# Two-layer trunk: gated feed-forwards, gated linear recurrence and attention

A Trainium2 kernel in raw Bass, and a series of changes to it. Each change is traced through the code, then its result is given.

Five engine programs run side by side and are ordered only by semaphores, whose wait values Python code works out while the kernel is built. SP streams weight chunks into four `raw` slots; ACT's `ring` writes the high half of each chunk to `whi`, and PE multiplies high and low halves into the eight banks of `ps`, three matmuls per product. The recurrent part has 16 gate blocks of 88 rows: blocks 0 to 10 sit in rows 0 to 87 of the 11 tiles, while blocks 11 to 15 lie spread over the remaining 40 rows and are moved by SP through `block_u` and `block_gates`. PE counts each finished gate product on `for_act`, ACT reads it through a Sigmoid and counts on `gate_made`, and DVE multiplies `i_gate` into `u` in `u_gated`. PE reuses a bank after its `bank_read` count or, for gates, its `gate_made` count.

## The inputs

The reference program's inputs, by name, type and shape:

~~~text
x: float32 [1, 512, 1024]
norm_ffn1: float32 [2, 1024]
ffn1_w_gate: float32 [2, 1024, 2816]
ffn1_w_up: float32 [2, 1024, 2816]
ffn1_w_down: float32 [2, 2816, 1024]
norm_mix: float32 [2, 1024]
w_in: float32 [2, 1024, 7936]
gate_bias: float32 [2, 2048]
conv_w: float32 [2, 4, 1408]
conv_b: float32 [2, 1408]
rg_w_a: float32 [2, 16, 88, 88]
rg_b_a: float32 [2, 1408]
rg_w_x: float32 [2, 16, 88, 88]
rg_b_x: float32 [2, 1408]
rg_lambda: float32 [2, 1408]
w_up_a: float32 [2, 1408, 1024]
q_gain: float32 [2, 64]
k_gain: float32 [2, 64]
rel_table: float32 [2, 16, 257]
w_up_b: float32 [2, 1024, 1024]
w_out: float32 [2, 1024, 1024]
norm_ffn2: float32 [2, 1024]
ffn2_w_gate: float32 [2, 1024, 2816]
ffn2_w_up: float32 [2, 1024, 2816]
ffn2_w_down: float32 [2, 2816, 1024]
~~~

## The kernel

This version passes the check below. Parts that the changes do not touch are left out, as marked.

~~~python
from contextlib import ExitStack
import numpy as np
import concourse.bass as bass
from concourse import mybir
F32, F32R = mybir.dt.float32, mybir.dt.float32r
ACT, ALU = mybir.ActivationFunctionType, mybir.AluOpType
P = 128
D, S, DEPTH = 1024, 512, 2
HEADS, HD, CHUNK = 16, 64, 64
REL_CLIP, CONV, LRU_C, EPS = 128, 4, 8.0, 1e-6
RNN = ((4 * D // 3 + P - 1) // P) * P
RB = RNN // 16
FF = ((8 * D // 3 + P - 1) // P) * P
KD, KR, KF, KS = D // P, RNN // P, FF // P, S // P
PAIR = 2 * P
TURNS = FF // PAIR
SLOTS, AHEAD = 4, 3
IDLE_TURNS = (16, 4)
CW = 4 * PAIR
XR0, YR0, Q0 = 0, RNN, 2 * RNN
K0, V0, G0 = Q0 + D, Q0 + 2 * D, Q0 + 3 * D
NB = RNN // RB
REST, MAIN = P - RB, KR
GROUPS = [[0, 1], [2, 3, 11], [4, 5, 12], [6, 7, 13], [8, 9, 10, 14, 15]]
GATED = [b for group in GROUPS for b in group]
HELD = 4
ORDER = np.concatenate([np.r_[t * RB:(t + 1) * RB, MAIN * RB + t * REST:MAIN * RB + (t + 1) * REST] for t in range(KR)])
def pieces(b):
    first, last = (b - MAIN) * RB, (b - MAIN + 1) * RB
    return [(t, RB + max(first - t * REST, 0), RB + min(last - t * REST, REST), max(t * REST - first, 0))
            for t in range(first // REST, (last - 1) // REST + 1)]
def rest_of(t):
    return [b for b in range(MAIN, NB) if any(p[0] == t for p in pieces(b))]
def moved(l, b, step):
    turn = (b - MAIN) % step
    return 16 * (sum(len(pieces(n)) for n in range(MAIN + turn, b + 1, step))
                 + l * sum(len(pieces(n)) for n in range(MAIN + turn, NB, step)))
def gates_through(l, b):
    return l * 2 * NB + 2 * (GATED.index(b) + 1)
G8 = [(0, 4), (4, 8)]
# ... lines 41 to 43 left out
UP_A = [G11A, G11A, G11B, G11B]
XR_CHUNKS = (KR // 2) * len(G8) + 1
FFN_CHUNKS = TURNS * 4 + (KD // 2) * len(G22)
MIX_CHUNKS = 2 * XR_CHUNKS + len(GROUPS) + sum(map(len, UP_A)) + 2 * KD + 2 * KD + KD + KD + KD
CHUNKS = 2 * FFN_CHUNKS + MIX_CHUNKS
BEFORE_ATTENTION = FFN_CHUNKS + MIX_CHUNKS - 3 * KD
PAR, NPAR = {}, 0
# ... lines 51 to 54 left out
RELW = 2 * REL_CLIP + 1
RELPAD = 3 * P - 1
RELROW = 5 * P
SCRATCH = 2048
LINE = 512
SMALL_END = 190
TURNED = [(0, KS * P, (0,)), (KS * P, KS * P, (1, 3)), (2 * KS * P, 2 * P, (2,))]
LATE, EARLY = (2, 3), (1, 0)
ENDS = [(0, KD // 2), (KD // 2, KD - 2), (KD - 2, KD - 1), (KD - 1, KD)]
BANDS_HELD = 3
HALF_LN2 = 0.5 * float(np.log(2.0))
TINY = 1e-37
PER_TURN = {"hi_made": 4, "lo_made": 4, "chunk_begun": 4, "for_dve": 4, "silu_made": 2, "to_split": 2,
            "split_hi": 2, "split_lo": 2,
            **{f"bank_read{b}": 1 for b in range(4)}, **{f"raw_loaded{s}": 16 for s in range(SLOTS)}}
class Count:
    def __init__(self, start):
        self.n, self.loops = start, {}
    def value(self):
        v = self.n
# ... lines 75 to 77 left out
class Counts:
# ... lines 79 to 82 left out
    def step(self, sem, by=1):
        self.all[self.names[id(sem)]].n += by
    def made(self, sem, by=1):
        self.step(sem, by)
        return by
    def now(self, sem, back=0):
        self.step(sem, -back)
        v = self.all[self.names[id(sem)]].value()
        self.step(sem, back)
        return v
    def next(self, sem, by=1):
        self.step(sem, by)
        return self.now(sem)
    def enter(self, kind, table, reg, first=0):
        self.open[kind] = (table, first, {n: c.n for n, c in self.all.items()})
        for n, c in self.all.items():
            c.loops[kind] = (reg, table.get(n, 0))
            c.n -= first * table.get(n, 0)
    def leave(self, kind, passes):
        table, first, before = self.open.pop(kind)
        for n, c in self.all.items():
# ... lines 104 to 108 left out
def trunk(nc, x_in, w_gate1, w_up1, w_down1, w_in, rg_band, w_up_a, w_up_b, w_out, w_gate2, w_up2, w_down2,
          params, rel_rev, first_gain, out):
    rel_rows = nc.dram_tensor("rel_rows", (DEPTH * HEADS, RELROW), F32)
    rel_band = nc.dram_tensor("rel_band", (DEPTH * HEADS, P, S), F32)
    ctx = ExitStack()
    with ctx:
        def sb(name, shape, dt=F32):
            return ctx.enter_context(nc.sbuf_tensor(name, shape, dt))
        def views(*parts):
            made = []
            with ExitStack() as scope:
                for n, (name, shape, dt) in enumerate(parts):
                    made.append(scope.enter_context(nc.sbuf_tensor(name, shape, dt)))
            return made
        def sem(name):
            return ctx.enter_context(nc.semaphore(name))
# ... lines 125 to 146 left out
        R = KR * S
# ... lines 148 to 158 left out
        TRI, N = P * (KS * (KS + 1) // 2), KD * S
# ... lines 160 to 172 left out
        ps = ctx.enter_context(nc.psum_tensor("ps", [P, 8, S], F32))
# ... lines 174 to 221 left out
        def end_block(n, c):
            if c == 0:
                return ps[:, n * KS // 2:(n + 1) * KS // 2, :]
            a, b = ENDS[c]
            return ps[:, 2 * (c - 1) + n, 0:KS // 2 * (b - a) * P].rearrange("p (t w) -> p t w", t=KS // 2)
        STARTS = {"lo_made": SLOTS}
        def counts(**starts):
            return Counts(counted, {**STARTS, **starts})
        def mix_bank(n):
            return 2 + n % 6
        def in_turn(*order):
            bank, n = {}, 2
            for kind, first, last in order:
                for t in range(first, last):
                    bank[kind, t] = mix_bank(n)
                    n += 1
            return bank
        BANK = in_turn(("xr", 0, 6), ("gate", 0, 4), ("xr", 6, 8), ("gate", 4, 10), ("xr", 8, 10), ("gate", 10, 16),
                       ("xr", 10, 11), ("gate", 16, 22), ("yr", 0, 2), ("gate", 22, 32), ("yr", 2, KR), ("g", 0, KD),
                       ("ua", 0, KD), ("qk", 0, 2 * KD))
        V_BANKS = [4, 5, 2, 3, 6, 4, 5, 7]
        UB_T, OUT_T = 0, KD
        TURN_BANK, OUT_BANK, GB_BANK = ((4, 5), (1, 3), (4, 5)), 6, 7
        def score_at(t, e, i):
            b = {3: 2 * e + 1, 2: 2 * e, 1: TURN_BANK[2][e] if t else 2 * e + 1, 0: 2 * e}[i]
            at = 3 * P if i == 0 and t else 0
            return b, slice(at, at + (i + 1) * P)
        block = ctx.enter_context(nc.Block())
        @block.sync
        def _(sp):
            C = counts(lo_made=0)
# ... lines 253 to 262 left out
            def pairs(w, kt, l, col, n_pairs, groups):
                v_ = rows(w, kt)
                for j in range(n_pairs):
                    for a, b in (groups[j] if isinstance(groups[0], list) else groups):
                        load(v_[:, bass.ds(l * kt + a, b - a), col + j * PAIR:col + (j + 1) * PAIR], (b - a, PAIR))
            def ffn(w_gate, w_up, w_down, l, behind_first=None):
                g_, u_ = rows(w_gate, KD), rows(w_up, KD)
                if behind_first:
                    for w in (g_, u_):
                        for a, b in G8:
                            load(w[:, bass.ds(l * KD + a, 4), 0:PAIR], (4, PAIR))
                            if w is g_ and a == 0:
                                behind_first()
                first = 1 if behind_first else 0
                with sp.Fori(first, TURNS) as i:
                    C.enter("turn", PER_TURN, i, first)
                    for w in (g_, u_):
                        for a, b in G8:
                            load(w[:, bass.ds(l * KD + a, 4), bass.ds(i * PAIR, PAIR)], (4, PAIR))
                    C.leave("turn", TURNS)
                pairs(w_down, KF, l, 0, KD // 2, G22)
            def u_moves(l, b):
                slot = (b - MAIN) % HELD
                sp.wait_ge(u_split, l * KR + pieces(b)[-1][0] + 1)
                if b - MAIN >= HELD:
                    sp.wait_ge(for_act, KD + gates_through(l, b - HELD))
                for t, first, last, to in pieces(b):
                    sp.dma_start(block_u[slot][to:to + last - first, :, :].bitcast(F32),
                                 u_parts[first:last, :, t, :].bitcast(F32)).then_inc(u_moved[slot], 16)
            def gates_move(l, b):
                sp.wait_ge(gate_made, gates_through(l, b))
                for t, first, last, to in pieces(b):
                    sp.dma_start(i_and_r[first:last, :, t, :],
                                 block_gates[(b - MAIN) % 2][to:to + last - first, :, :]
                                 ).then_inc(gates_moved[(b - MAIN) % 2], 16)
# ... lines 298 to 303 left out
            for l in range(DEPTH):
# ... lines 305 to 311 left out
                bands = rg_band.rearrange("l p n -> p l n")
                def gate_weights(n):
                    first = 2 * RB * sum(len(group) for group in GROUPS[:n])
                    last = first + 2 * RB * len(GROUPS[n])
                    load(bands[:, bass.ds(l, 1), first:last], (1, last - first), RB)
                def half_pair(base, j, g):
                    a, b = G8[g]
                    load(win[:, bass.ds(l * KD + a, b - a), base + j * PAIR:base + (j + 1) * PAIR], (b - a, PAIR))
                def last_tile(base):
                    load(win[:, bass.ds(l * KD, KD), base + (KR - 1) * P:base + KR * P], (KD, P))
                pairs(w_in, KD, l, XR0, 3, G8)
                gate_weights(0)
                pairs(w_in, KD, l, XR0 + 3 * PAIR, 1, G8)
                gate_weights(1)
                pairs(w_in, KD, l, XR0 + 4 * PAIR, 1, G8)
                gate_weights(2)
                last_tile(XR0)
                u_moves(l, 11)
                gate_weights(3)
                half_pair(YR0, 0, 0)
                u_moves(l, 12)
                half_pair(YR0, 0, 1)
                gates_move(l, 11)
                gate_weights(4)
                u_moves(l, 13)
                half_pair(YR0, 1, 0)
                half_pair(YR0, 1, 1)
                gates_move(l, 12)
                half_pair(YR0, 2, 0)
                u_moves(l, 14)
                half_pair(YR0, 2, 1)
                gates_move(l, 13)
                half_pair(YR0, 3, 0)
                u_moves(l, 15)
                half_pair(YR0, 3, 1)
                half_pair(YR0, 4, 0)
                gates_move(l, 14)
                gates_move(l, 15)
                half_pair(YR0, 4, 1)
                last_tile(YR0)
                pairs(w_in, KD, l, G0, KD // 2, G8)
                pairs(w_up_a, KR, l, 0, KD // 2, UP_A)
                pairs(w_in, KD, l, Q0, KD, G8)
                sp.wait_ge(band_masked, C.next(band_masked))
                sp.wait_ge(rel_stored, 32)
                def band_of(head):
                    n = head % BANDS_HELD
# ... lines 359 to 393 left out
        def _(pool):
            C = counts()
# ... lines 396 to 419 left out
        def _(act):
            C = counts()
            place = [0]
            def ring(n=1):
                for _ in range(n):
                    s = place[0] % SLOTS
                    place[0] += 1
                    act.wait_ge(chunk_begun, C.next(chunk_begun))
                    act.wait_ge(raw_loaded[s], C.next(raw_loaded[s], 16))
                    nc.scalar.activation(whi[:, s, :], raw[:, s, :], ACT.Copy).then_inc(hi_made, C.made(hi_made))
            def col(name, j=0):
                return par[:, PAR[name] + j:PAR[name] + j + 1]
            def hi_of(dst, src):
                act.wait_ge(to_split, C.next(to_split))
                nc.scalar.activation(dst, src, ACT.Copy).then_inc(split_hi, C.made(split_hi))
            def squared(t, src):
                act.wait_ge(square_used, C.next(square_used))
                nc.scalar.activation(square[:, t % 2, :], src, ACT.Square).then_inc(square_made, C.made(square_made))
            def summed(ahead):
                C.step(square_used, ahead)
                act.wait_ge(square_used, C.now(square_used))
                C.step(square_used, -ahead)
# ... lines 442 to 458 left out
            def ffn(gains, ends=False, first=None, behind=None, ahead=2):
                sum_high()
                ring(ahead)
                rstd_from(4)
                if first:
                    first()
                with act.Fori(0, TURNS) as i:
                    C.enter("turn", PER_TURN, i)
                    for m in range(2):
                        C.step(bank_read[m])
                        act.wait_ge(bank_read[m], C.now(bank_read[m]))
                        nc.scalar.activation(gate[:, m, :], gate[:, m, :], ACT.Silu
                                             ).then_inc(silu_made, C.made(silu_made))
                    ring(2)
                    for m in range(2):
                        C.step(bank_read[2 + m])
                        hi_of(act_hi[:, :, :].rearrange("p k s -> p (k s)")[:, bass.ds((i * 2 + m) * S, S)],
                              tmp[:, m, :])
                    ring(2)
                    C.leave("turn", TURNS)
                if behind:
                    behind()
                for j in range(KD // 2):
                    ring(len(G22) - (2 if j == 0 else 0) - (AHEAD if ends and j == KD // 2 - 1 else 0))
                    for t in (2 * j, 2 * j + 1):
                        if ends:
                            C.step(bank_read[4 + t % 4])
                        else:
                            renewed(t, 4 + t % 4, gains(t))
# ... lines 488 to 499 left out
            for t in range(KD):
                if t < KD // 2:
                    C.step(bank_read[t])
                else:
                    act.wait_ge(split_lo, t + 1)
                    nc.scalar.activation(x[:, t, :], ps[:, t, :], ACT.Copy
                                         ).then_inc(bank_read[t], C.made(bank_read[t]))
# ... lines 507 to 517 left out
            for l in range(DEPTH):
# ... lines 519 to 527 left out
                def conv_init(t):
                    act.wait_ge(xr_scaled, C.next(xr_scaled))
                    nc.scalar.activation(u[:, t, :], ps[:, BANK["xr", t], :], ACT.Identity,
                                         scale=col("conv_w", (CONV - 1) * KR + t), bias=col("conv_b", t)
                                         ).then_inc(conv_begun, C.made(conv_begun))
                def conv_hi(t):
                    C.step(bank_read[BANK["xr", t]])
                    act.wait_ge(bank_read[BANK["xr", t]], C.now(bank_read[BANK["xr", t]]))
                    nc.scalar.activation(u_hi[:, t, :], u[:, t, :], ACT.Copy).then_inc(split_hi, C.made(split_hi))
                def gates(*blocks):
                    for b in blocks:
                        n = b - MAIN
                        if n >= 0 and (l or n >= 2):
                            act.wait_ge(gates_moved[n % 2], moved(l, b, 2) - 16 * len(pieces(b)))
                        for g in range(2):
                            if n >= 0:
                                dst = block_gates[n % 2][0:RB, 1 - g, :]
                            else:
                                dst = (i_gate if g else r)[0:RB, b, :]
                            act.wait_ge(for_act, C.next(for_act))
                            nc.scalar.activation(dst, ps[0:RB, BANK["gate", 2 * GATED.index(b) + g], :],
                                                 ACT.Sigmoid, bias=col("b_x" if g else "b_a", b)[0:RB, :]
                                                 ).then_inc(gate_made, C.made(gate_made))
                def decayed(first, last):
                    for m in range(first, last):
                        act.wait_ge(gated, C.next(gated))
                        nc.scalar.activation(scan[:, m, :], r[:, m, :], ACT.Tanh, scale=decay[:, 0, m:m + 1]
                                             ).then_inc(tanh_made, C.made(tanh_made))
# ... lines 556 to 573 left out
                conv_init(5)
                ring()
                gates(0, 1)
                conv_hi(4)
                conv_hi(5)
                ring(2)
                act.wait_ge(decay_made, C.next(decay_made))
                conv_init(6)
                conv_init(7)
                ring()
                gates(2, 3, 11)
                conv_hi(6)
                conv_hi(7)
                ring(2)
                conv_init(8)
                conv_init(9)
                ring()
                gates(4, 5, 12)
                conv_hi(8)
                conv_hi(9)
                ring(2)
                conv_init(10)
                gates(6, 7)
                conv_hi(10)
                gates(13)
                ring()
                decayed(0, 2)
                ring()
                decayed(2, 4)
                ring()
                gates(8, 9, 10, 14, 15)
                ring()
                decayed(4, KR)
                act.preload_act_table_set("natural_log_exp_and_others")
                act.wait_ge(tanh_made, C.now(tanh_made))
                for m in range(KR + 2):
                    if m >= 2:
                        act.wait_ge(diff_made, C.next(diff_made))
                        nc.scalar.activation(scan[:, m - 2, :], scan[:, m - 2, :], ACT.Exp, scale=0.5, bias=HALF_LN2
                                             ).then_inc(drive_made, C.made(drive_made))
                    if m < KR:
                        nc.scalar.activation(gate[:, m % 2, :], scan[:, m, :], ACT.Ln, bias=1.0)
                        nc.scalar.activation(scan[:, m, :], scan[:, m, :], ACT.Ln, bias=TINY
                                             ).then_inc(logs_made, C.made(logs_made))
                        nc.scalar.activation(r[:, m, :], r[:, m, :], ACT.Exp, scale=decay[:, 1, m:m + 1])
                    if m % 2 and m <= KR:
                        ring()
                ring()
                for t in range(KR + 2):
                    if t < KR:
                        b = BANK["yr", t]
                        C.step(bank_read[b])
                        act.wait_ge(bank_read[b], C.now(bank_read[b]))
                        nc.scalar.activation(y[:, t, :], y[:, t, :], ACT.Gelu_apprx_tanh
                                             ).then_inc(gelu_made, C.made(gelu_made))
                    if t == KR:
                        act.preload_act_table_set("sigmoid_and_others")
                    if t >= 2:
                        hi_of(ya_hi[:, t - 2, :], tmp[:, t % 2, :])
                    if t in (1, 3, 5, 7, 9, 11):
                        ring()
                for t in range(KD):
                    if t % 2 == 0 and t:
                        ring()
                    b = BANK["g", t]
                    C.step(bank_read[b])
                    act.wait_ge(bank_read[b], C.now(bank_read[b]))
                    nc.scalar.activation(ya_out[:, t, :], ya_out[:, t, :], ACT.Sigmoid, bias=col("gate", t)
                                         ).then_inc(ga_act, C.made(ga_act))
# ... lines 643 to 728 left out
        def _(dve):
            C = counts(square_used=2)
# ... lines 731 to 745 left out
            def summed(t):
                if t >= 2:
                    added(t - 1)
                if t == KD - 1:
                    added(t)
                    sum_low()
# ... lines 752 to 763 left out
            def ffn(gain, ends=False, behind=None):
                with dve.Fori(0, TURNS) as i:
                    C.enter("turn", PER_TURN, i)
                    for m in range(2):
                        dve.wait_ge(for_dve, C.next(for_dve))
                        nc.vector.tensor_tensor(gate[:, m, :], ps[:, m, :], rstd, ALU.mult
                                                ).then_inc(bank_read[m], C.made(bank_read[m]))
                    for m in range(2):
                        dve.wait_ge(split_lo, C.now(split_lo, 1 - m))
                        dve.wait_ge(for_dve, C.next(for_dve))
                        nc.vector.tensor_tensor(tmp[:, m, :], ps[:, 2 + m, :], rstd, ALU.mult
                                                ).then_inc(bank_read[2 + m], C.made(bank_read[2 + m]))
                    for m in range(2):
                        dve.wait_ge(silu_made, C.next(silu_made))
                        dve.wait_ge(bank_read[2 + m], C.now(bank_read[2 + m]))
                        nc.vector.tensor_tensor(tmp[:, m, :], tmp[:, m, :], gate[:, m, :], ALU.mult
                                                ).then_inc(to_split, C.made(to_split))
                    for m in range(2):
                        at = bass.ds((i * 2 + m) * S, S)
                        lo_of(act_lo[:, :, :].rearrange("p k s -> p (k s)")[:, at], tmp[:, m, :],
                              act_hi[:, :, :].rearrange("p k s -> p (k s)")[:, at])
                    C.leave("turn", TURNS)
                if behind:
                    behind()
                for t in range(KD):
                    dve.wait_ge(for_dve, C.next(for_dve))
                    nc.vector.scalar_tensor_tensor(x[:, t, :], ps[:, 4 + t % 4, :], 0.5, x[:, t, :], ALU.mult, ALU.add
                                                   ).then_inc(bank_read[4 + t % 4], C.made(bank_read[4 + t % 4]))
                    if ends:
                        for c in {KD - 3: (0, 1), KD - 1: (2, 3)}.get(t, ()):
                            a, b = ENDS[c]
                            dve.wait_ge(end_turned[1], c + 1)
                            nc.vector.tensor_copy(y_tok[:, KS // 2:KS, a * P:b * P], end_block(1, c)
                                                  ).then_inc(out_made[1], 1)
                    else:
                        dve.wait_ge(bank_read[4 + t % 4], C.now(bank_read[4 + t % 4]))
                        renewed(t, gain)
# ... lines 801 to 821 left out
            for l in range(DEPTH):
# ... lines 823 to 862 left out
                def xr_out(b):
                    dve.wait_ge(for_dve, C.next(for_dve))
                    nc.vector.tensor_tensor(ps[:, b, :], ps[:, b, :], rstd_mix[:, :], ALU.mult
                                            ).then_inc(xr_scaled, C.made(xr_scaled))
                def scaled(dst, b):
                    dve.wait_ge(for_dve, C.next(for_dve))
                    nc.vector.tensor_tensor(dst, ps[:, b, :], rstd_mix[:, :], ALU.mult
                                            ).then_inc(bank_read[b], C.made(bank_read[b]))
                def conv(t):
                    b = BANK["xr", t]
                    dve.wait_ge(conv_begun, C.next(conv_begun))
                    for back in range(1, CONV):
# ... lines 875 to 877 left out
                        if back < CONV - 1:
                            ins.then_inc(conv_step, C.made(conv_step))
                            dve.wait_ge(conv_step, C.now(conv_step))
                        else:
                            ins.then_inc(bank_read[b], C.made(bank_read[b]))
                def yr_out(t):
                    scaled(y[:, t, :], BANK["yr", t])
                def ga_out(t):
                    scaled(ya_out[:, t, :], BANK["g", t])
                def u_made(*tiles):
                    for t in tiles:
                        xr_out(BANK["xr", t])
                    dve.wait_ge(xr_scaled, C.now(xr_scaled))
                    if tiles[0] == 2:
                        dve.wait_ge(col_turned, C.next(col_turned))
                        nc.vector.tensor_copy(rstd_col[:, :], ps[:, 1, 0:S:P]).then_inc(bank_read[1], C.made(bank_read[1]))
                    for t in tiles:
                        conv(t)
                    for t in tiles:
                        dve.wait_ge(split_hi, C.next(split_hi))
                        nc.vector.tensor_tensor(u_lo[:, t, :], u[:, t, :], u_hi[:, t, :].bitcast(F32), ALU.subtract
                                                ).then_inc(u_split, C.made(u_split))
                def u_gated(*tiles):
                    for t in tiles:
                        for b in rest_of(t):
                            dve.wait_ge(gates_moved[(b - MAIN) % 2], moved(l, b, 2))
                        nc.vector.tensor_tensor(u[:, t, :], u[:, t, :], i_gate[:, t, :], ALU.mult
                                                ).then_inc(gated, C.made(gated))
                u_made(0, 1)
                u_made(2, 3)
                u_made(4, 5)
                u_made(6, 7)
                u_made(8, 9)
                u_gated(0, 1)
                u_made(10)
                u_gated(2, 3)
                yr_out(0)
                yr_out(1)
                u_gated(4, 5, 6, 7, 8, 9, 10)
                for m in range(KR + 3):
                    if m in (3, 7, 11):
                        yr_out((m + 1) // 2)
                        yr_out((m + 1) // 2 + 1)
                    if m < KR:
                        dve.wait_ge(logs_made, C.next(logs_made))
                        nc.vector.tensor_tensor(scan[:, m, :], scan[:, m, :], gate[:, m % 2, :], ALU.subtract
                                                ).then_inc(diff_made, C.made(diff_made))
                    if m >= 3:
# ... lines 926 to 942 left out
                for t in range(KR):
# ... lines 944 to 947 left out
                    if t + 2 < KR:
                        dve.wait_ge(split_lo, C.now(split_lo))
                        gated_h(t + 2)
                dve.wait_ge(split_lo, C.now(split_lo))
                nc.vector.memset(bias_of[0][0:CHUNK, S - CHUNK:S], -1e30)
                nc.vector.memset(bias_of[1][0:CHUNK, S - CHUNK:S], -1e30)
# ... lines 954 to 956 left out
                for t in range(KD):
                    b = BANK["ua", t]
                    dve.wait_ge(for_dve, C.next(for_dve))
                    dve.wait_ge(ga_act, C.next(ga_act))
                    nc.vector.tensor_tensor(ya_out[:, t, :], ps[:, b, :], ya_out[:, t, :], ALU.mult
# ... lines 962 to 1067 left out
                for t in range(KD):
                    b = mix_bank(OUT_T + t)
                    dve.wait_ge(for_dve, C.next(for_dve))
                    nc.vector.tensor_tensor(x[:, t, :], ps[:, b, :], x[:, t, :], ALU.add
                                            ).then_inc(bank_read[b], C.made(bank_read[b]))
# ... lines 1073 to 1080 left out
        def _(pe):
            C = counts(square_used=2)
            place = [0]
            begun = [True]
            def chunk():
                s = place[0] % SLOTS
                place[0] += 1
                pe.wait_ge(lo_made, C.next(lo_made))
                begun[0] = False
                return s
            def product(b, w_hi, w_lo, x_hi, x_lo, start, stop):
                ins = pe.matmul(ps[:, b, :], w_hi, x_lo, start=start, stop=False)
                if not begun[0]:
                    ins.then_inc(chunk_begun, C.made(chunk_begun))
                    begun[0] = True
                pe.matmul(ps[:, b, :], w_hi, x_hi, start=False, stop=False)
                return pe.matmul(ps[:, b, :], w_lo, x_hi, start=False, stop=stop)
            def columns(s, at, m):
                return whi[:, s, at + m * P:at + (m + 1) * P], wlo[:, s, at + m * P:at + (m + 1) * P]
            gate_in = {}
            def bank_free(b):
                pe.wait_ge(bank_read[b], C.now(bank_read[b]))
                if b in gate_in:
                    pe.wait_ge(gate_made, gate_in.pop(b))
            def pair(groups, kt, banks, hi, lo, ready, wait, behind=None):
                for g, (a, z) in enumerate(groups):
                    s = chunk()
                    for m, b in enumerate(banks):
                        if g == 0:
                            bank_free(b)
                        for kk in range(a, z):
                            if wait and m == 0:
                                pe.wait_ge(split_lo, C.next(split_lo))
                            ins = product(b, *columns(s, (kk - a) * PAIR, m), hi[:, kk, :], lo[:, kk, :],
                                          kk == 0, kk == kt - 1)
                        if g == len(groups) - 1:
                            ins.then_inc(ready, C.made(ready))
                            C.step(bank_read[b])
                    if behind:
                        behind(g)
            def single(b, hi, lo, ready):
                s = chunk()
                bank_free(b)
                for kk in range(KD):
                    ins = product(b, *columns(s, kk * P, 0), hi[:, kk, :], lo[:, kk, :], kk == 0, kk == KD - 1)
                ins.then_inc(ready, C.made(ready))
                C.step(bank_read[b])
            def summed(b):
                C.step(square_made, KD)
                C.step(square_used, KD - 1)
                pe.wait_ge(norm_split, C.next(norm_split))
                pe.wait_ge(bank_read[b], C.now(bank_read[b]))
                pe.matmul(ps[:, b, :], ones[:, :], square_lo[:, 0, :], start=True, stop=False)
                pe.matmul(ps[:, b, :], ones[:, :], square_hi[:, 0, :], start=False, stop=True
                          ).then_inc(square_used, C.made(square_used))
                C.step(bank_read[b])
            def end_turn(c):
                a, b = ENDS[c]
                for n in range(2):
                    block_ = end_block(n, c)
                    for t in range(KS // 2):
                        for f in range(a, b):
                            at = (n * KS // 2 + t) * P
                            ins = pe.transpose(block_[:, t, (f - a) * P:(f - a + 1) * P], x[:, f, at:at + P], ident[:, :])
                    ins.then_inc(end_turned[n], 1)
            def ending(g):
                if g == 0:
                    for b in range(KS):
                        pe.wait_ge(bank_read[b], C.now(bank_read[b]))
                    end_turn(0)
                if g == 2:
                    for b in (4, 5):
                        pe.wait_ge(bank_read[b], C.now(bank_read[b]))
                    for n in range(2):
                        pe.wait_ge(out_made[n], 1)
                    end_turn(1)
            def ffn(ends=False):
                C.step(rstd_made)
                pair(G8, KD, (0, 1), h_hi, h_lo, for_dve, True)
                pair(G8, KD, (2, 3), h_hi, h_lo, for_dve, False,
                     lambda g: g == 0 and summed(4))
                with pe.Fori(1, TURNS) as i:
                    C.enter("turn", PER_TURN, i, 1)
                    pair(G8, KD, (0, 1), h_hi, h_lo, for_dve, False)
                    pair(G8, KD, (2, 3), h_hi, h_lo, for_dve, False)
                    C.leave("turn", TURNS)
                for j in range(KD // 2):
                    pair(G22, KF, (4 + 2 * (j % 2), 5 + 2 * (j % 2)), act_hi, act_lo, for_dve, j == 0,
                         ending if ends and j == KD // 2 - 1 else None)
            def turning(times, n):
# ... lines 1171 to 1173 left out
            turning(IDLE_TURNS[0], 0)
            def x_turned(part):
                for n in range(KS):
                    pe.wait_ge(x_loaded[part * KS + n], 16)
                    for t in range(part * KD // 2, (part + 1) * KD // 2):
                        ins = pe.transpose(ps[:, t, n * P:(n + 1) * P], x_tok[:, n, t * P:(t + 1) * P], ident[:, :])
                        if n == KS - 1:
                            ins.then_inc(for_act, C.made(for_act))
                            C.step(bank_read[t])
                    if not part and n < KS - 1:
                        turning(IDLE_TURNS[1], n + 1)
            x_turned(0)
            x_turned(1)
            for l in range(DEPTH):
# ... lines 1188 to 1192 left out
                def columns_turned(g):
                    if g == 0:
                        pe.wait_ge(rstd_made, C.next(rstd_made))
                        pe.wait_ge(bank_read[1], C.now(bank_read[1]))
                        for n in range(KS):
                            at = slice(n * P, (n + 1) * P)
                            ins = pe.transpose(ps[:, 1, at], rstd_mix[:, at], ident[:, :])
                        ins.then_inc(col_turned, C.made(col_turned))
                        C.step(bank_read[1])
                def xr(t, **how):
                    pair(G8, KD, (BANK["xr", t], BANK["xr", t + 1]), h_hi, h_lo, for_dve, t == 0, **how)
                def yr(t):
                    pair(G8, KD, (BANK["yr", t], BANK["yr", t + 1]), h_hi, h_lo, for_dve, False)
                def gates(group):
                    s = chunk()
                    for n, b in enumerate(group):
                        if b < MAIN:
                            pe.wait_ge(u_split, l * KR + b + 1)
                            x_hi, x_lo = u_hi[0:RB, b, :], u_lo[0:RB, b, :]
                        else:
                            slot = (b - MAIN) % HELD
                            pe.wait_ge(u_moved[slot], moved(l, b, HELD))
                            x_hi, x_lo = block_u[slot][0:RB, 0, :], block_u[slot][0:RB, 1, :]
                        for g in range(2):
                            to, at = BANK["gate", 2 * GATED.index(b) + g], (2 * n + g) * RB
                            bank_free(to)
                            w_hi, w_lo = whi[0:RB, s, at:at + RB], wlo[0:RB, s, at:at + RB]
                            ins = pe.matmul(ps[0:RB, to, :], w_hi, x_lo, start=True, stop=False)
                            if not begun[0]:
                                ins.then_inc(chunk_begun, C.made(chunk_begun))
                                begun[0] = True
                            pe.matmul(ps[0:RB, to, :], w_hi, x_hi, start=False, stop=False)
                            pe.matmul(ps[0:RB, to, :], w_lo, x_hi, start=False, stop=True
                                      ).then_inc(for_act, C.made(for_act))
                            gate_in[to] = gates_through(l, b) - 1 + g
                xr(0, behind=norm_behind)
                xr(2, behind=columns_turned)
                xr(4)
                gates(GROUPS[0])
                xr(6)
                gates(GROUPS[1])
                xr(8)
                gates(GROUPS[2])
                single(BANK["xr", KR - 1], h_hi, h_lo, for_dve)
                gates(GROUPS[3])
                yr(0)
                gates(GROUPS[4])
                yr(2)
                yr(4)
                yr(6)
                yr(8)
                single(BANK["yr", KR - 1], h_hi, h_lo, for_dve)
                for t in range(0, KD, 2):
                    pair(G8, KD, (BANK["g", t], BANK["g", t + 1]), h_hi, h_lo, for_dve, False)
                for t in range(0, KD, 2):
                    pair(UP_A[t // 2], KR, (BANK["ua", t], BANK["ua", t + 1]), ya_hi, ya_lo, for_dve,
                         t == 0)
                def head_sums(t):
                    for n in (t, t + 1):
                        C.step(square_made)
                        pe.wait_ge(square_split, C.next(square_split))
                        pe.wait_ge(bank_read[n % 2], C.now(bank_read[n % 2]))
                        pe.matmul(ps[:, n % 2, :], ones_head[:, :], square_lo[:, n % 2, :], start=True, stop=False)
                        pe.matmul(ps[:, n % 2, :], ones_head[:, :], square_hi[:, n % 2, :], start=False, stop=True
                                  ).then_inc(square_used, C.made(square_used))
                        C.step(bank_read[n % 2])
                for t in range(0, 2 * KD, 2):
                    pair(G8, KD, (BANK["qk", t], BANK["qk", t + 1]), h_hi, h_lo, for_dve, False)
                    if t:
                        head_sums(t - 2)
                def scores(t, blocks):
                    for i in blocks:
# ... lines 1265 to 1268 left out
                        for e in range(2):
                            b, part = score_at(t, e, i)
                            head = slice(e * HD, (e + 1) * HD)
                            pe.matmul(ps[:, b, part], q[head, t, i * P:(i + 1) * P], k[head, t, 0:(i + 1) * P],
                                      start=True, stop=True).then_inc(scored, C.made(scored))
                    for i in blocks:
                        for e in range(2):
                            C.step(bank_read[score_at(t, e, i)[0]])
                for half in range(2):
                    for a in range(0, KD, 2):
                        s = chunk()
                        for t in range(KS):
# ... lines 1281 to 1283 left out
                            for kk in (a, a + 1):
# ... lines 1285 to 1288 left out
                                if not begun[0]:
                                    ins.then_inc(chunk_begun, C.made(chunk_begun))
                                    begun[0] = True
                                pe.matmul(ps[:, b, :], h_hi[:, kk, tok], w, start=False, stop=False)
                                ins = pe.matmul(ps[:, b, :], h_hi[:, kk, tok], wlo[:, s, at:at + S], start=False,
                                                stop=kk == KD - 1)
                            if a == KD - 2:
                                ins.then_inc(for_dve, C.made(for_dve))
                                C.step(bank_read[b])
                        if (half, a) == (0, 0):
# ... lines 1299 to 1304 left out
                def gate_b(kks):
# ... lines 1306 to 1310 left out
                    if kk == KD - 1:
                        ins.then_inc(gb_made, C.made(gb_made))
                        C.step(bank_read[GB_BANK])
                def turn(g):
                    _, _, keys = TURNED[g]
                    for e in range(2):
                        pe.wait_ge(bank_read[TURN_BANK[g][e]], C.now(bank_read[TURN_BANK[g][e]]))
                        at = 0
                        for j in keys:
                            for i in range(j, KS):
                                ins = pe.transpose(ps[:, TURN_BANK[g][e], at:at + P],
                                                   prob[e][:, tri(i) + j * P:tri(i) + (j + 1) * P], ident[:, :])
                                at += P
                        ins.then_inc(turned[e], C.made(turned[e]))
                        C.step(bank_read[TURN_BANK[g][e]])
                def weighted(t):
                    for b in (*TURN_BANK[0], *TURN_BANK[1], OUT_BANK):
                        pe.wait_ge(bank_read[b], C.now(bank_read[b]))
                    for g, (_, _, keys) in enumerate(TURNED):
                        at = 0
                        for j in keys:
# ... lines 1332 to 1336 left out
                            at += (KS - j) * P
                    ins.then_inc(heads_out, C.made(heads_out))
                    C.step(bank_read[OUT_BANK])
                for t in range(KD):
# ... lines 1341 to 1373 left out
def tri(i):
    return P * (i * (i + 1) // 2)
def kernel(**inputs):
# ... lines 1377 to 1379 left out
    def tiles(v):
        return v.reshape(DEPTH, -1, P).transpose(0, 2, 1)
# ... lines 1382 to 1402 left out
    args = [nc.dram_tensor(n, v.shape, mybir.dt.from_np(v.dtype), kind="ExternalInput").ap()
            for n, v in arrays.items()]
    args.append(nc.dram_tensor("out", (1, S, D), F32, kind="ExternalOutput").ap())
# ... lines 1406 to 1408 left out
~~~

## The check

Each version is built for the chip and then run in the instruction-level simulator with its race detector on. The run must end, and the outputs must be finite and agree with the reference within bounds. A version can fail by a data race (a PSUM bank conflict among them), a semaphore race, a deadlock, NaN or inf, wrong values, a read of memory that it has not written, or a refusal by the build. The simulator fills memory that was never written with NaN and refuses most reads of bytes that still belong to an earlier tile.

## Change 1, to the kernel above

This one passes the check and is taken as given; a later change starts from it.

~~~diff
--- before.py
+++ after.py
@@ -21,7 +21,7 @@
 K0, V0, G0 = Q0 + D, Q0 + 2 * D, Q0 + 3 * D
 NB = RNN // RB
 REST, MAIN = P - RB, KR
-GROUPS = [[0, 1], [2, 3, 11], [4, 5, 12], [6, 7, 13], [8, 9, 10, 14, 15]]
+GROUPS = [[0, 1], [2, 3], [4, 5, 11], [6, 7, 12, 13], [8, 14, 9, 15, 10]]
 GATED = [b for group in GROUPS for b in group]
 HELD = 4
 ORDER = np.concatenate([np.r_[t * RB:(t + 1) * RB, MAIN * RB + t * REST:MAIN * RB + (t + 1) * REST] for t in range(KR)])
@@ -229,16 +229,11 @@
             return Counts(counted, {**STARTS, **starts})
         def mix_bank(n):
             return 2 + n % 6
-        def in_turn(*order):
-            bank, n = {}, 2
-            for kind, first, last in order:
-                for t in range(first, last):
-                    bank[kind, t] = mix_bank(n)
-                    n += 1
-            return bank
-        BANK = in_turn(("xr", 0, 6), ("gate", 0, 4), ("xr", 6, 8), ("gate", 4, 10), ("xr", 8, 10), ("gate", 10, 16),
-                       ("xr", 10, 11), ("gate", 16, 22), ("yr", 0, 2), ("gate", 22, 32), ("yr", 2, KR), ("g", 0, KD),
-                       ("ua", 0, KD), ("qk", 0, 2 * KD))
+        def laid(kind, *banks):
+            return {(kind, t): b for t, b in enumerate(banks)}
+        BANK = {**laid("xr", 2, 3, 4, 5, 2, 3, 4, 5, 2, 3, 4), **laid("gate", *[6, 7, 0, 1] * (NB // 2)),
+                **laid("yr", 5, 2, 7, 6, 3, 4, 5, 2, 7, 6, 3), **laid("g", 4, 5, 6, 7, 2, 3, 4, 5),
+                **laid("ua", 6, 7, 2, 3, 4, 5, 6, 7), **laid("qk", *[mix_bank(n) for n in range(2 * KD)])}
         V_BANKS = [4, 5, 2, 3, 6, 4, 5, 7]
         UB_T, OUT_T = 0, KD
         TURN_BANK, OUT_BANK, GB_BANK = ((4, 5), (1, 3), (4, 5)), 6, 7
@@ -324,29 +319,29 @@
                 pairs(w_in, KD, l, XR0 + 3 * PAIR, 1, G8)
                 gate_weights(1)
                 pairs(w_in, KD, l, XR0 + 4 * PAIR, 1, G8)
+                u_moves(l, 11)
                 gate_weights(2)
                 last_tile(XR0)
-                u_moves(l, 11)
                 gate_weights(3)
+                u_moves(l, 12)
                 half_pair(YR0, 0, 0)
-                u_moves(l, 12)
+                gate_weights(4)
                 half_pair(YR0, 0, 1)
-                gates_move(l, 11)
-                gate_weights(4)
                 u_moves(l, 13)
                 half_pair(YR0, 1, 0)
                 half_pair(YR0, 1, 1)
-                gates_move(l, 12)
+                gates_move(l, 11)
                 half_pair(YR0, 2, 0)
                 u_moves(l, 14)
                 half_pair(YR0, 2, 1)
+                u_moves(l, 15)
+                gates_move(l, 12)
                 gates_move(l, 13)
                 half_pair(YR0, 3, 0)
-                u_moves(l, 15)
+                gates_move(l, 14)
                 half_pair(YR0, 3, 1)
+                gates_move(l, 15)
                 half_pair(YR0, 4, 0)
-                gates_move(l, 14)
-                gates_move(l, 15)
                 half_pair(YR0, 4, 1)
                 last_tile(YR0)
                 pairs(w_in, KD, l, G0, KD // 2, G8)
@@ -580,30 +575,28 @@
                 act.wait_ge(decay_made, C.next(decay_made))
                 conv_init(6)
                 conv_init(7)
+                gates(2, 3)
                 ring()
-                gates(2, 3, 11)
                 conv_hi(6)
                 conv_hi(7)
                 ring(2)
                 conv_init(8)
                 conv_init(9)
+                gates(4, 5, 11)
                 ring()
-                gates(4, 5, 12)
                 conv_hi(8)
                 conv_hi(9)
-                ring(2)
+                ring()
                 conv_init(10)
                 gates(6, 7)
                 conv_hi(10)
-                gates(13)
+                gates(12, 13)
+                ring(2)
+                decayed(0, 2)
+                gates(8, 14, 9, 15, 10)
+                ring(2)
+                decayed(2, KR)
                 ring()
-                decayed(0, 2)
-                ring()
-                decayed(2, 4)
-                ring()
-                gates(8, 9, 10, 14, 15)
-                ring()
-                decayed(4, KR)
                 act.preload_act_table_set("natural_log_exp_and_others")
                 act.wait_ge(tanh_made, C.now(tanh_made))
                 for m in range(KR + 2):
@@ -899,6 +892,7 @@
                                                 ).then_inc(u_split, C.made(u_split))
                 def u_gated(*tiles):
                     for t in tiles:
+                        dve.wait_ge(gate_made, gates_through(l, t))
                         for b in rest_of(t):
                             dve.wait_ge(gates_moved[(b - MAIN) % 2], moved(l, b, 2))
                         nc.vector.tensor_tensor(u[:, t, :], u[:, t, :], i_gate[:, t, :], ALU.mult
@@ -908,12 +902,10 @@
                 u_made(4, 5)
                 u_made(6, 7)
                 u_made(8, 9)
-                u_gated(0, 1)
                 u_made(10)
-                u_gated(2, 3)
+                u_gated(0, 1, 2, 3, 4, 5, 6, 7, 8, 9, 10)
                 yr_out(0)
                 yr_out(1)
-                u_gated(4, 5, 6, 7, 8, 9, 10)
                 for m in range(KR + 3):
                     if m in (3, 7, 11):
                         yr_out((m + 1) // 2)
@@ -1201,8 +1193,8 @@
                         C.step(bank_read[1])
                 def xr(t, **how):
                     pair(G8, KD, (BANK["xr", t], BANK["xr", t + 1]), h_hi, h_lo, for_dve, t == 0, **how)
-                def yr(t):
-                    pair(G8, KD, (BANK["yr", t], BANK["yr", t + 1]), h_hi, h_lo, for_dve, False)
+                def yr(t, **how):
+                    pair(G8, KD, (BANK["yr", t], BANK["yr", t + 1]), h_hi, h_lo, for_dve, False, **how)
                 def gates(group):
                     s = chunk()
                     for n, b in enumerate(group):
@@ -1235,8 +1227,7 @@
                 gates(GROUPS[2])
                 single(BANK["xr", KR - 1], h_hi, h_lo, for_dve)
                 gates(GROUPS[3])
-                yr(0)
-                gates(GROUPS[4])
+                yr(0, behind=lambda g: g == 0 and gates(GROUPS[4]))
                 yr(2)
                 yr(4)
                 yr(6)
@@ -1251,7 +1242,7 @@
                     for n in (t, t + 1):
                         C.step(square_made)
                         pe.wait_ge(square_split, C.next(square_split))
-                        pe.wait_ge(bank_read[n % 2], C.now(bank_read[n % 2]))
+                        bank_free(n % 2)
                         pe.matmul(ps[:, n % 2, :], ones_head[:, :], square_lo[:, n % 2, :], start=True, stop=False)
                         pe.matmul(ps[:, n % 2, :], ones_head[:, :], square_hi[:, n % 2, :], start=False, stop=True
                                   ).then_inc(square_used, C.made(square_used))
~~~

## Change 2, on top of change 1

This one passes the check and is taken as given; later changes start from it.

~~~diff
--- before.py
+++ after.py
@@ -611,19 +611,24 @@
                         nc.scalar.activation(r[:, m, :], r[:, m, :], ACT.Exp, scale=decay[:, 1, m:m + 1])
                     if m % 2 and m <= KR:
                         ring()
-                ring()
-                for t in range(KR + 2):
-                    if t < KR:
+                def gelu(*tiles):
+                    for t in tiles:
                         b = BANK["yr", t]
                         C.step(bank_read[b])
                         act.wait_ge(bank_read[b], C.now(bank_read[b]))
                         nc.scalar.activation(y[:, t, :], y[:, t, :], ACT.Gelu_apprx_tanh
                                              ).then_inc(gelu_made, C.made(gelu_made))
-                    if t == KR:
+                ring()
+                gelu(0, 1, 2, 3)
+                ring()
+                gelu(4, 5, 6, 7)
+                ring()
+                gelu(8, 9, 10)
+                for t in range(KR):
+                    hi_of(ya_hi[:, t, :], tmp[:, t % 2, :])
+                    if t == 2:
                         act.preload_act_table_set("sigmoid_and_others")
-                    if t >= 2:
-                        hi_of(ya_hi[:, t - 2, :], tmp[:, t % 2, :])
-                    if t in (1, 3, 5, 7, 9, 11):
+                    if t in (1, 4, 7, 10):
                         ring()
                 for t in range(KD):
                     if t % 2 == 0 and t:
@@ -892,7 +897,6 @@
                                                 ).then_inc(u_split, C.made(u_split))
                 def u_gated(*tiles):
                     for t in tiles:
-                        dve.wait_ge(gate_made, gates_through(l, t))
                         for b in rest_of(t):
                             dve.wait_ge(gates_moved[(b - MAIN) % 2], moved(l, b, 2))
                         nc.vector.tensor_tensor(u[:, t, :], u[:, t, :], i_gate[:, t, :], ALU.mult
~~~

## Change 3, on top of change 2

~~~diff
--- before.py
+++ after.py
@@ -897,6 +897,7 @@
                                                 ).then_inc(u_split, C.made(u_split))
                 def u_gated(*tiles):
                     for t in tiles:
+                        dve.wait_ge(gate_made, gates_through(l, t))
                         for b in rest_of(t):
                             dve.wait_ge(gates_moved[(b - MAIN) % 2], moved(l, b, 2))
                         nc.vector.tensor_tensor(u[:, t, :], u[:, t, :], i_gate[:, t, :], ALU.mult
~~~

Before each multiply in u_gated, DVE now also waits until gate_made reaches gates_through(l, t). Two things are to be checked: whether that count, in the order in which ACT runs gates, covers the write of i_gate[0:RB, t, :], and whether gate_made can reach it without any DVE work that comes after the wait.

`GATED` reads 0, 1, 2, 3, 4, 5, 11, 6, 7, 12, 13, 8, 14, 9, 15, 10. ACT calls `gates(0, 1)`, `gates(2, 3)`, `gates(4, 5, 11)`, `gates(6, 7)`, `gates(12, 13)` and `gates(8, 14, 9, 15, 10)`: the same order, each block once. A block raises `gate_made` twice, with `r` first and `i_gate` second, so `gates_through(l, t)` is the count raised by the write of `i_gate[0:RB, t, :]` itself: 2 for tile 0, 32 for tile 10 in layer 0. The wait covers the write.

For tiles 0 to 9 the `gates_moved` waits that follow already lie behind a higher count, since `gates_move` awaits `gates_through(l, b)`: 4 against 14 for tile 1, 28 against 30 for tile 9. Tile 10 wants 32 against 30. ACT takes block 10 straight after 15. PE's block 10 needs `u_split` from `u_made(10)`, placed before `u_gated`, and banks 0 and 1, released by block 9 at counts 27 and 28. `decayed(0, 2)`, ahead of these gates, needs only tiles 0 and 1. No path leads to later DVE work.

Verdict: it passes the check.

Result: the version passed the check.

## Change 4, on top of change 2

~~~diff
--- before.py
+++ after.py
@@ -596,7 +596,6 @@
                 gates(8, 14, 9, 15, 10)
                 ring(2)
                 decayed(2, KR)
-                ring()
                 act.preload_act_table_set("natural_log_exp_and_others")
                 act.wait_ge(tanh_made, C.now(tanh_made))
                 for m in range(KR + 2):
~~~

One ring() call is taken out of the ACT program, between decayed(2, KR) and the preload of natural_log_exp_and_others. Two things are to be checked: whether ACT's ring calls still match, in number and whi slot, the chunks that SP loads and PE takes, and whether each chunk's hi_made arrives without ACT first waiting on work that needs that chunk.

Each turn of `ring` waits for 16 more on `raw_loaded[s]`, writes one `whi` slot and raises `hi_made` by one. From `conv_init(5)` to the preload, the version it starts from has 1+2+1+2+1+1+2+2+1 = 13 turns per layer; here there are 12. SP still loads, and PE still takes, `CHUNKS` per layer. In the starting version the turns equal these, since a surplus turn would wait for a load that never comes and a missing one would leave PE waiting. ACT is now one turn short per layer, two over `DEPTH = 2`. The slot stays right: `s = place[0] % SLOTS` counts turns, so the n-th turn still serves the n-th chunk, only later in the program.

The two chunks without a turn are therefore the last two, in the last `pair(G22, ...)`. `wlo` is what `whi` leaves of `raw`, so a chunk's `lo_made` follows its `hi_made`. PE parks in `chunk()` on `lo_made`, ACT has no `ring` left to raise `hi_made`, and `for_dve` for x tiles 6 and 7 is never raised, so DVE parks too. Nothing can move.

Verdict: it deadlocks.

Result: the version deadlocked.

~~~text
DeadlockException: Deadlock detected!
simulate(): machine quiescent with 47 timeline(s) still parked — deadlock:
  core 0 I-1031: parked on SemWait { wait: SyncWait { sync_type: semaphore, id: 100, ant_name: Some("hi_made"), wait_mode: sem_ge_reg, wait_value: None, wait_reg: Some("Pool_tmp_1028") }, receive_overhead_ns: 35 }
  core 0 I-1032: parked on DeviceAcquire { device: Engine { engine: Pool, component: WAIT_STAGE }, role: OTHER, parts: DeviceParts { mask: 65535, mode: 0 } }
  core 0 I-15599: parked on DeviceAcquire { device: Engine { engine: PE, component: WAIT_STAGE }, role: OTHER, parts: DeviceParts { mask: 65535, mode: 0 } }
  core 0 I-15599: parked on SemWait { wait: SyncWait { sync_type: semaphore, id: 101, ant_name: Some("lo_made"), wait_mode: sem_ge_imm, wait_value: Some(469), wait_reg: None }, receive_overhead_ns: 29 }
[cut]
~~~

## Change 5, on top of change 2

~~~diff
--- before.py
+++ after.py
@@ -575,8 +575,8 @@
                 act.wait_ge(decay_made, C.next(decay_made))
                 conv_init(6)
                 conv_init(7)
-                gates(2, 3)
                 ring()
+                gates(2, 3, 11)
                 conv_hi(6)
                 conv_hi(7)
                 ring(2)
@@ -897,6 +897,7 @@
                                                 ).then_inc(u_split, C.made(u_split))
                 def u_gated(*tiles):
                     for t in tiles:
+                        dve.wait_ge(gate_made, gates_through(l, t))
                         for b in rest_of(t):
                             dve.wait_ge(gates_moved[(b - MAIN) % 2], moved(l, b, 2))
                         nc.vector.tensor_tensor(u[:, t, :], u[:, t, :], i_gate[:, t, :], ALU.mult
~~~

ACT's gates(2, 3) moves behind the following ring() and becomes gates(2, 3, 11), and u_gated gains a wait on gate_made. Two things are to be checked: whether ACT's gates calls name each block once and in GATED order, so that for_act counts match PE's, and whether gate_made at gates_through(l, t) means that i_gate[0:RB, t, :] is written.

ACT now calls `gates(0, 1)`, `gates(2, 3, 11)`, `gates(4, 5, 11)`, so block 11 comes twice, while `GATED` and PE have it once, after 5. The first call for 11 waits for the ninth and tenth gates, which PE raises for block 4 in banks 6 and 7. `BANK["gate", 12]` and 13 are also 6 and 7, so ACT takes block 4's sums for block 11's and raises `gate_made` to 10.

ACT's own call for block 4 then waits for the eleventh gate, block 5's first, and reads bank 6. PE's block 11 writes bank 6 as the thirteenth gate; `bank_free(6)` asks for `gate_in[6]` = `gates_through(l, 4)` - 1 = 9, already raised by the false read. Nothing orders this write against block 4's read, in the same bank and quadrants: a collision by the Trainium skill's PSUM page.

The second place fails as well. Count 10 no longer stands for `i_gate[0:RB, 4, :]`, written at 12, and `gates_move(l, 12)` at 20 follows block 7, before block 12 is written. Both waits pass only after the clash at block 4.

Verdict: it fails with a data race.

Result: the version failed with a data race.

~~~text
PsumBankConflict: PSUM bank conflict (core 0): Activation READ(ps) and the earlier PE WRITE(ps) both use PSUM bank 6, partitions 0-31, and nothing orders them: the earlier instruction is PE instruction #1931 and engine Activation is only synchronized with PE instructions through #1925. Two engines may not access one 2048-byte PSUM bank within the same 32-partition quadrant at the same time, reads included and whether or not their bytes overlap (here partitions 0-87 on PE and 0-87 on Activation): the bank is one single-ported RAM per partition and the hardware does not arbitrate. On trn2 the NEFF runs to completion and NRT reports TRAINIUM_NC_ERROR_TYPE_PSUM_COLLISION (NRT_EXEC_COMPLETED_WITH_ERR, code 1004), a colliding read can return corrupted data and a colliding Activation or DVE write is mostly dropped; measured for every pairing of a PE write, an Activation read or write and a DVE read or write in one block, clean across quadrants and across banks. Order the two with a semaphore wait, or put them on different banks. (neuron-cc's scheduler fences such pairs, in a pass concourse does not run; Tile serializes the accesses to each PSUM bank.)
[cut]
~~~
